# A change to a kernel

A Trainium2 kernel in raw Bass. Each change is traced through the code before it is run; then its result is given, and at the end why.

## The inputs

From the reference program:

~~~python
D_MODEL = 2048
BATCH = 1
SEQ = 256
DEPTH = 1
HEAD_DIM = 128
MIX_WIDTH = D_MODEL
A_WIDTH = MIX_WIDTH // 2
B_WIDTH = MIX_WIDTH - A_WIDTH
A_HEADS = A_WIDTH // HEAD_DIM
B_SUB_DIM = HEAD_DIM // 2
B_HEADS = B_WIDTH // (2 * B_SUB_DIM)
B_VDIM = 2 * B_SUB_DIM
IN_WIDTH = 3 * A_WIDTH + 3 * B_WIDTH
D_FF = 5632
ROPE_THETA = 500000.0
ROPE_FRACTION = 4
DILATED_PATTERNS = ((128, 1), (512, 4), (2048, 16))
Q_BLOCK = 128
EPS = 1e-6
kernel_name = "hybrid_dilated_diff_macaron_block"
_drawn_inputs = setup_inputs
def setup_inputs(seed: int = 0) -> dict:
    key = jax.random.key(seed)
    ks = jax.random.split(key, 20)
    f32 = jnp.float32
    def nrm(k, shape, scale):
        return jax.random.normal(k, shape, f32) * scale
    def gain(k, shape):
        return 1.0 + 0.02 * jax.random.normal(k, shape, f32)
    return {
        "x": jax.random.normal(ks[0], (BATCH, SEQ, D_MODEL), f32),
        "ffn1_norm": gain(ks[1], (DEPTH, D_MODEL)),
        "ffn1_w_in": nrm(ks[2], (DEPTH, D_MODEL, 2 * D_FF), D_MODEL ** -0.5),
        "ffn1_w_out": nrm(ks[3], (DEPTH, D_FF, D_MODEL), D_FF ** -0.5),
        "mix_norm": gain(ks[4], (DEPTH, D_MODEL)),
        "w_in": nrm(ks[5], (DEPTH, D_MODEL, IN_WIDTH), D_MODEL ** -0.5),
        "a_q_norm": gain(ks[6], (DEPTH, HEAD_DIM)),
        "a_k_norm": gain(ks[7], (DEPTH, HEAD_DIM)),
        "b_q_norm": gain(ks[8], (DEPTH, B_SUB_DIM)),
        "b_k_norm": gain(ks[9], (DEPTH, B_SUB_DIM)),
        "lambda_q1": nrm(ks[10], (DEPTH, B_SUB_DIM), 0.1),
        "lambda_k1": nrm(ks[11], (DEPTH, B_SUB_DIM), 0.1),
        "lambda_q2": nrm(ks[12], (DEPTH, B_SUB_DIM), 0.1),
        "lambda_k2": nrm(ks[13], (DEPTH, B_SUB_DIM), 0.1),
        "a_out_norm": gain(ks[14], (DEPTH, HEAD_DIM)),
        "b_out_norm": gain(ks[15], (DEPTH, B_VDIM)),
        "w_out": nrm(ks[16], (DEPTH, MIX_WIDTH, D_MODEL), MIX_WIDTH ** -0.5),
        "ffn2_norm": gain(ks[17], (DEPTH, D_MODEL)),
        "ffn2_w_in": nrm(ks[18], (DEPTH, D_MODEL, 2 * D_FF), D_MODEL ** -0.5),
        "ffn2_w_out": nrm(ks[19], (DEPTH, D_FF, D_MODEL), D_FF ** -0.5),
    }
def setup_inputs(seed=0):
    import zlib
    import numpy as np
    out = dict(_drawn_inputs(seed))
    spreads = {}
    factors = {'ffn1_norm': 4.724,
     'a_q_norm': 5.378,
     'a_k_norm': 5.477,
     'b_q_norm': 6.316,
     'b_k_norm': 5.483,
     'lambda_q1': 200.0,
     'a_out_norm': 99.676,
     'b_out_norm': 123.568,
     'ffn2_norm': 26.12,
     'lambda_q2': 59.568,
     'lambda_k2': 26.12}
    for name, (base, spread) in spreads.items():
        noise = np.random.default_rng([zlib.crc32(name.encode()), seed]).standard_normal(out[name].shape)
        drawn = base * np.exp(spread * noise) if base else spread * noise
        out[name] = __import__('jax').numpy.asarray(drawn.astype(out[name].dtype))
    for name, factor in factors.items():
        out[name] = (out[name] * factor).astype(out[name].dtype)
    return out
~~~

## The kernel

This version passes the check below. Parts that the changes do not touch are left out, as marked.

~~~python
from contextlib import ExitStack
import numpy as np
import concourse.bass as bass
from concourse import mybir
ALU = mybir.AluOpType
ACT = mybir.ActivationFunctionType
F32 = mybir.dt.float32
F32R = mybir.dt.float32r
I32 = mybir.dt.int32
AX_X = mybir.AxisListType.X
P = 128
SEQ = 256
TT = SEQ // P
# ... lines 14 to 17 left out
NC = 512
KT = 4
KD = D // P
# ... lines 21 to 29 left out
RAW = 4
RING = 4
UK = 2
PARTS_D = [KT] * (KD // KT)
# ... lines 34 to 38 left out
KS = 5
K_PLAIN = KD - 2 * KS
IN_LOOPS = FFN_ITERS - 1
IN_FIRST = 16
G0, G1, U0, U1, B11, B12, B21, B22, T1 = range(9)
# ... lines 44 to 48 left out
IN_SUMS = 5
# ... lines 50 to 59 left out
IN_ORDER = [unit for i in range(IN_LOOPS) for unit in loop_units(i)]
# ... lines 61 to 63 left out
LAST = {}
for v, (i, name, _, _, _) in enumerate(IN_ORDER):
    FIRST.setdefault((i, name), v)
    LAST[i, name] = v
# ... lines 68 to 79 left out
LONG_RAW = ((0, 0, 0), (0, 2, 0), (2, 0, 0), (TSLOT, 0, 1), (2, 2, 0), (1, 2, 0), (TSLOT, 0, 3), (1, 0, 2), (3, 0, 0),
            (3, 2, 0), (2, 0, 0), (0, 2, 4), (2, 2, 0), (3, 0, 0), (3, 2, 0))
SHORT_RAW = LONG_RAW[:X3] + ((3, 0, 0), (TSLOT, 0, 4), (3, 2, 0))
PERIODS = ((0, 0, (3, 4)), (0, 1, (6, 7)), (0, 2, (9, 10)), (1, 0, (0, 1)), (1, 1, (3,)), (1, 2, (4,)), (1, 3, (6,)))
N_LONG = 4
OUT_ENDS = OUT_FIRST + N_LONG * LONG + (len(PERIODS) - N_LONG) * SHORT
OUT_UNITS = OUT_ENDS + 8
END_SLOTS = (2, 0, 1, 3)
OUT_LANDED = [2 + len(PERIODS)] * 2 + [2 + len(PERIODS) + N_LONG] * 2
SUMS = IN_SUMS * IN_LOOPS + 4 * len(PERIODS)
# ... lines 90 to 93 left out
def out_source(v):
    if v < OUT_FIRST:
        return v // 2, v % 2 * UK, 1, 0
    if v >= OUT_ENDS:
        slot = END_SLOTS[(v - OUT_ENDS) // 2]
# ... lines 99 to 101 left out
    slot, k0, made = (LONG_RAW if m < N_LONG else SHORT_RAW)[w]
# ... lines 103 to 110 left out
UNIT = np.cumsum([0, UNITS_IN, OUT_UNITS, 2 * GROUPS * SEG, 8 * len(PARTS_D), UNITS_IN, OUT_UNITS]).tolist()
READS = np.cumsum([[0, 0, 0], [1, 0, 0], [2, 2, 0], [6, 6, 0], [1, 2, 1], [1, 0, 0], [2, 2, 0]], axis=0).tolist()
IN1, OUT1, QKV, PROJ, IN2, OUT2 = range(6)
# ... lines 114 to 136 left out
def hybrid_layer_kernel(nc, x, ffn1_norm, ffn1_w_in, ffn1_w_out, mix_norm, w_in, a_q_norm, a_k_norm, b_q_norm,
# ... lines 138 to 143 left out
    with ExitStack() as ctx:
# ... lines 145 to 161 left out
        h_hi = sb("h_hi", [P, KD, SEQ], F32R)
        h_lo = sb("h_lo", [P, KD, SEQ], F32R)
        w_hi = sb("w_hi", [P, RING, UK, NC], F32R)
        w_lo = sb("w_lo", [P, RING, UK, NC], F32R)
# ... lines 166 to 173 left out
        with ExitStack() as loaded:
            w_raw = sb("w_raw", [P, RAW, KT, NC], F32, loaded)
        with ExitStack() as sums:
            sb("w_plain", [P, RAW - 1, KT, NC], F32, sums)
            t_1 = sb("t_1", [P, KS, NC], F32, sums)
            b_11 = sb("b_11", [P, KS, NC], F32, sums)
            b_12 = sb("b_12", [P, KS, NC], F32, sums)
            b_21 = sb("b_21", [P, KS, NC], F32, sums)
            b_22 = sb("b_22", [P, KS, NC], F32, sums)
            s_hi = sb("s_hi", [P, 4, KT, P], F32R, sums)
            act_raw = sb("act_raw", [P, IN_LOOPS * KT, SEQ], F32, sums)
        sb("w_room", [P, RAW, KT, NC])
# ... lines 186 to 188 left out
        wide = act_raw[:, 0:2 * KS, :]
        s_raw = act_raw[:, 2 * KS:4 * KS, :].rearrange("p a s -> p (a s)").rearrange("p (f k s) -> p f k s", k=KS, s=P)
# ... lines 191 to 221 left out
        acc = [ctx.enter_context(nc.psum_tensor(f"acc{i}", [P, TT, NC], F32)) for i in range(2)]
        turn = [ctx.enter_context(nc.psum_tensor(f"turn{i}", [P, TT * NC], F32)) for i in range(2)]
# ... lines 224 to 230 left out
        banks = acc + [turn[1][:, :].rearrange("p (t n) -> p t n", n=NC)]
# ... lines 232 to 258 left out
        raw_landed = [sem(f"raw_landed{i}") for i in range(RAW)]
        hi_ready = sem("hi_ready")
        lo_ready = sem("lo_ready")
# ... lines 262 to 277 left out
        sum_ready = sem("sum_ready")
# ... lines 279 to 309 left out
        first_half = sem("first_half")
# ... lines 311 to 321 left out
        def in_raw(piece):
            if piece < B11:
                k0 = UK if piece == U1 else 0
                return w_raw[:, PIECE_SLOT[piece], k0:k0 + PIECE_K[piece][1], :]
            return {B11: b_11, B12: b_12, B21: b_21, B22: b_22, T1: t_1}[piece][:, :, :]
# ... lines 327 to 332 left out
        def tail():
            return [(SEG * (GROUPS - 1) + i, sum(TAIL[:i]), count) for i, count in enumerate(TAIL)]
# ... lines 335 to 337 left out
        def _(sp):
            def load(src, col, k0, count, slot, freed=None):
                if freed is not None:
                    sp.wait_ge(lo_ready, freed)
                sp.dma_start(w_raw[:, slot % RAW, 0:count, :],
                             src[:, k0:k0 + count, bass.ds(col, NC)]).then_inc(raw_landed[slot % RAW], 16)
            def load_chunk(src, col, parts, stage, p0, first=0, last=None):
                for j in range(first, len(parts) if last is None else last):
                    load(src, col, sum(parts[:j]), parts[j], j, 2 * (p0 + j - RAW + 1) + UNIT[stage])
            def load_first(src, s_in, first=0, last=2 * len(PARTS_D)):
                for n in range(first, last):
                    load(src, n // len(PARTS_D) * FF, n % len(PARTS_D) * KT, KT, n, UNIT[s_in] + 2 * (n - RAW + 1))
            def load_in(src, s_in, i, piece, freed=None):
                if freed is not None:
                    sp.wait_ge(lo_ready, UNIT[s_in] + IN_FIRST + freed + 1)
                elif piece < B11:
                    sp.wait_ge(lo_ready, UNIT[s_in] + 2 * (PIECE_SLOT[piece] + len(PARTS_D) + 1))
                elif s_in == IN2:
                    sp.wait_ge(units_used, UNIT[s_in])
                col = (i + 1) * NC + (piece in (U0, U1, B12, B22)) * FF
                if piece < B11:
                    k0, count = PIECE_K[piece]
                    landed = up_landed if piece == U1 else raw_landed[PIECE_SLOT[piece]]
                else:
                    k0, count = K_PLAIN + (KS if piece in (B21, B22) else 0), KS
                    landed = block_landed[piece - B11]
                sp.dma_start(in_raw(piece), src[:, k0:k0 + count, col:col + NC]).then_inc(landed, 16)
            def load_loop(src, s_in, i):
                later = i + 1 < IN_LOOPS
                if later:
                    load_in(src, s_in, i + 1, B11, LAST[i, "P1"])
                if i:
                    load_in(src, s_in, i, U1, LAST[i - 1, "UA"])
                    load_in(src, s_in, i, U0, LAST[i - 1, "UC"])
                if later:
                    for piece, user in ((B12, "P7"), (B22, "P3"), (G0, "GB"), (G1, "GC"), (B21, "P4")):
                        load_in(src, s_in, i + 1, piece, LAST[i, user])
# ... lines 375 to 382 stand in the diff
                down = tiled(w2)
                for slot, user in ((0, "GB"), (1, "UA"), (2, "UC"), (3, "P4")):
                    load(down, slot // 2 * NC, slot % 2 * KT, KT, slot,
                         UNIT[s_in] + IN_FIRST + LAST[IN_LOOPS - 1, user] + 1)
                for m, (p, g, js) in enumerate(PERIODS[:N_LONG]):
                    at, prev = UNIT[s_out] + period_at(m), UNIT[s_out] + period_at(m) - LONG
                    a, b, j = 2 * p * NC, (2 * p + 1) * NC, S_BLOCKS[g] * KT
                    load(down, a, j, KT, 0, prev + Q4 + 1 if m else UNIT[s_out] + 2)
# ... lines 391 to 395 left out
                if gain is not None:
                    sp.wait_ge(act_ready, ROUNDS)
                    sp.wait_ge(s_raw_ready, S_GROUPS)
                    sp.dma_start(gain_row[:, :], gain.to_broadcast([P, D])).then_inc(gain_landed, 16)
# ... lines 400 to 406 left out
                for m in range(N_LONG, len(PERIODS)):
# ... lines 408 to 412 left out
                    sp.wait_ge(sum_ready, SUMS * n + IN_SUMS * IN_LOOPS + 4 * (m + 1))
# ... lines 414 to 416 left out
            gate_up1 = tiled(ffn1_w_in)
            half = NC // 2
            sp.dma_start(x_sb[:, :, 0:half], x_dram[:, :, 0:half]).then_inc(x_half_landed, 16)
            sp.dma_start(w_raw[:, 0, 0:UK, :], gate_up1[:, 0:UK, 0:NC]).then_inc(w_half_landed[0], 16)
            sp.dma_start(x_sb[:, :, half:NC], x_dram[:, :, half:NC]).then_inc(x_landed[0], 16)
            sp.dma_start(w_raw[:, 0, UK:KT, :], gate_up1[:, UK:KT, 0:NC]).then_inc(raw_landed[0], 16)
            for c in range(1, 4):
                cols = slice(c * NC, (c + 1) * NC)
                sp.dma_start(x_sb[:, :, cols], x_dram[:, :, cols]).then_inc(x_landed[c], 16)
                if c == 1:
                    sp.dma_start(w_raw[:, 1, 0:UK, :], gate_up1[:, KT:KT + UK, 0:NC]).then_inc(w_half_landed[1], 16)
                    sp.dma_start(w_raw[:, 1, UK:KT, :], gate_up1[:, KT + UK:2 * KT, 0:NC]).then_inc(raw_landed[1], 16)
# ... lines 429 to 441 stand in the diff
                sp.dma_start(dst, gain.to_broadcast([P, gain.shape[1]])).then_inc(const_landed, 16)
            for n, gain in enumerate((a_q_norm, a_k_norm)):
                sp.dma_start(gain_col[:, n:n + 1], gain.rearrange("o d -> d o")).then_inc(const_landed, 16)
            for n, gain in enumerate((b_q_norm, b_k_norm)):
                for c in range(2):
                    sp.dma_start(gain_col[SUB * c:SUB * (c + 1), TT + n:TT + n + 1],
                                 gain.rearrange("o d -> d o")).then_inc(const_landed, 16)
            for n, vec in enumerate((lambda_q1, lambda_k1, lambda_q2, lambda_k2)):
                sp.dma_start(lam_in[:, n, :], vec.to_broadcast([P, SUB])).then_inc(const_landed, 16)
            for piece in (G1, U1, U0):
                load_in(gate_up1, IN1, 0, piece)
            ffn(ffn1_w_in, ffn1_w_out, IN1, OUT1, mix_norm)
            qkv_w = tiled(w_in)
            for g in range(GROUPS):
                base = (GROUP_AT[g] // 2) * 3 * (D // 2) + (GROUP_AT[g] % 2) * NC
                for kind in range(3):
                    if g == 0 and kind == 0:
                        for slot, units in ((0, 4), (1, 6), (2, 6), (3, 8)):
                            load(qkv_w, base, KT * slot, KT, slot, UNIT[OUT1] + OUT_ENDS + units)
                    else:
                        load_chunk(qkv_w, base + kind * (D // 2), PARTS_D, QKV, SEG * g + 4 * kind)
                if g == 0:
                    sp.wait_ge(units_used, UNIT[QKV])
                    sp.dma_start(mask[:, :, :], consts[:, P:P + TT * SEQ]
                                 .rearrange("p (t s) -> p t s", t=TT)).then_inc(mask_landed, 16)
            sp.wait_ge(rows_ready, ROWS[R_MIX] - UNREADY)
            sp.dma_start(gain_row[:, :], ffn2_norm.to_broadcast([P, D])).then_inc(gain_landed, 16)
            proj_w = tiled(w_out)
            for n, (c, j) in enumerate(PROJ_ORDER):
                load(proj_w, c * NC, GROUP_AT[j] * KT, KT, n, 2 * (n - RAW + 1) + UNIT[PROJ])
            ffn(ffn2_w_in, ffn2_w_out, IN2, OUT2, None)
            for c in range(3):
                wait_read(sp, OUT2, c)
                sp.dma_start(out_dram[:, :, c * NC:(c + 1) * NC],
                             x_sb[:, :, c * NC:(c + 1) * NC]).then_inc(stored, 16)
            for t in range(TT):
                sp.wait_ge(last_rows, t + 1)
                sp.dma_start(out_dram[:, t, 3 * NC:4 * NC], x_sb[:, t, 3 * NC:4 * NC]).then_inc(stored, 16)
            sp.wait_ge(stored, 80)
# ... lines 481 to 498 stand in the diff
                    if split is not None and v % 2 == 0:
                        pe.wait_ge(turn_split, splits(split + v // 2 + 1))
                    k0, count = unit_k(parts, v)
                    unit(u0 + v, k0, count, lhs, bank, (v == 0,) * TT, (v == 2 * len(parts) - 1,) * TT)
            def bank_wait(stage, b, uses):
                if not isinstance(uses, int) or READS[stage][b] + uses:
                    pe.wait_ge(bank_free[b], uses + READS[stage][b])
            def turn_rows(r, buf, split, pair=None, copied=None):
# ... lines 507 to 512 left out
                for k in range(4):
                    for t in range(TT):
                        mm = nc.tensor.transpose(turn4[pair][:, k, t * P:(t + 1) * P],
                                                 rows[:, buf, t, k * P:(k + 1) * P], ident)
                mm.then_inc(rows_turned, 1)
            def turn_x(c, pair, ks):
                for k in ks:
                    for t in range(TT):
                        at = c * NC + k * P
                        mm = nc.tensor.transpose(turn4[pair][:, k, t * P:(t + 1) * P], x_sb[:, t, at:at + P], ident)
                return mm
            def turn_norm(c, split):
                pe.wait_ge(x_landed[c], 16)
                if split:
                    pe.wait_ge(turn_split, split)
                turn_x(c, xg_at[c], range(4)).then_inc(rows_turned, 1)
# ... lines 529 to 559 stand in the diff
                return lambda k: tuple(a[:, k0 + k, t * P:(t + 1) * P] for a in h)
            def sum_of(n):
                def part(k):
                    if k < KT:
                        return s_hi[:, n - 1, k, :], s_lo[:, n - 1, k, :]
                    return s_hi_more[:, n - 1, :], s_lo_more[:, n - 1, :]
                return part
            def early_pass(v, w, lhs, kks, start=False):
                for kk in kks:
                    k = UK * v + kk
                    for t in range(TT):
                        mm = nc.tensor.matmul(acc[0][:, t, :], lhs[:, k, t * P:(t + 1) * P], w[:, v, kk, :],
                                              start=start and kk == 0, stop=False)
                return mm
            def early_unit(v, split, count):
                pe.wait_ge(hi_ready, v + 1)
                early_pass(v, w_hi, h_hi, range(UK))
                pe.wait_ge(split, count)
                early_pass(v, w_hi, h_lo, range(UK))
                pe.wait_ge(lo_ready, v + 1)
                early_pass(v, w_lo, h_hi, range(UK)).then_inc(units_used, 1)
            def first_unit():
                pe.wait_ge(half_hi, 1)
                pe.wait_ge(first_hi, 1)
                early_pass(0, w_hi, h_hi, range(1), True)
                pe.wait_ge(x_landed[0], 16)
                turn_x(0, xg_at[0], range(2, 4)).then_inc(rows_turned, 1)
                pe.wait_ge(hi_ready, 1)
                early_pass(0, w_hi, h_hi, range(1, UK))
                pe.wait_ge(half_split, 1)
                early_pass(0, w_hi, h_lo, range(UK))
                pe.wait_ge(first_split, 1)
                early_pass(0, w_lo, h_hi, range(1))
                pe.wait_ge(lo_ready, 1)
                early_pass(0, w_lo, h_hi, range(1, UK)).then_inc(units_used, 1)
            def hidden_first(s_in, r0):
                u0 = UNIT[s_in]
                bank_wait(s_in, 0, 0)
                if s_in == IN1:
# ... lines 599 to 615 left out
            def hidden(s_in, i, r0, n):
                done = IN_LOOPS * n + i
                up = i > 0
                if i == 0 and s_in == IN2:
# ... lines 620 to 633 left out
                form(s_in, i, "P2", block_of(1, 0), banks[0][:, 0, :], False, False)
                turn_rows(r0 + i, 0, splits(r0), None, r0 + i)
                form(s_in, i, "P6", sum_of(2), partial[0], False, True)
                pe.wait_ge(turn_hi, r0 + i + 1)
                form(s_in, i, "P7", sum_of(3), product[6], True, True)
                pe.wait_ge(c12_seeded, done + 1)
                form(s_in, i, "P3", sum_of(4), banks[1][:, 0, :], False, False)
                pe.wait_ge(u3_seeded, done + 1)
                for name in ("GA", "GB", "GC"):
                    plain_unit(s_in, i, name, 0)
                form(s_in, i, "P4", block_of(1, 1), banks[0][:, 1, :], False, True)
            def hidden_last(s_in, n):
                pe.wait_ge(c22_seeded, IN_LOOPS * (n + 1))
# ... lines 647 to 659 stand in the diff
                return tuple(a[:, k0:k0 + UK, t * P:(t + 1) * P] for a in act)
            def out_sum(g, f):
                return tuple(a[:, 4 * g + f - 1, :].rearrange("p (k s) -> p k s", s=P) for a in h)
            def period(s_out, n, m):
                p, g, js = PERIODS[m]
                u0 = UNIT[s_out] + period_at(m)
                j = S_BLOCKS[g]
                begin, end = g == 0, m in (N_LONG - 2, len(PERIODS) - 1)
                opens, closes = m == N_LONG - 1, m == N_LONG - 2
                rounds = ROUNDS * n + 1
                def plain(w, jj, half, bank, start=False, stop=(False, False)):
                    unit(u0 + w, KT * jj + UK * half, UK, act, bank, (False, start), stop)
# ... lines 672 to 680 left out
                out_form(u0 + Q2, out_block(j, 1, 0), banks[0][:, 0, :], opens, False)
# ... lines 682 to 692 left out
                out_form(u0 + Q3, out_sum(g, 4), banks[1][:, 0, :], opens, False)
# ... lines 694 to 697 left out
                if m >= N_LONG:
                    plain(X3, js[0], 0, 1)
                    out_form(u0 + SHORT_Q4, out_block(j, 1, 1), banks[0][:, 1, :], False, False)
# ... lines 701 to 707 left out
                out_form(u0 + Q4, out_block(j, 1, 1), banks[0][:, 1, :], False, closes)
# ... lines 709 to 737 left out
            def turn_qk(u):
# ... lines 739 to 742 left out
                for a in range(2):
                    for t in range(TT):
                        mm = nc.tensor.transpose(qk_turn[:, a, t * P:(t + 1) * P],
                                                 qkv[:, g % 2, a, t, n * HD:(n + 1) * HD], ident)
                mm.then_inc(qk_turned, 1)
            def scores(u):
# ... lines 749 to 753 left out
                for c in range(subs):
                    part = slice(c * width, (c + 1) * width)
                    for t in range(TT):
                        mm = nc.tensor.matmul(score[:, c, t, :], qk_t[part, 0, t * P:(t + 1) * P],
                                              qk_t[part, 1, :], start=True, stop=True)
                mm.then_inc(scored, 1)
            def turn_weights(u):
                pe.wait_ge(weights_ready, u + 1)
                src = weights if u < B_HEADS else probs[:, 0]
                for kt in range(TT):
                    for t in range(TT):
                        mm = nc.tensor.transpose(w_turn[:, kt, t * P:(t + 1) * P],
                                                 src[:, t, kt * P:(kt + 1) * P], ident)
                mm.then_inc(w_turned, 1)
            def values(u):
# ... lines 769 to 773 left out
                for t in range(TT):
                    for kt in range(TT):
                        mm = nc.tensor.matmul(head_acc[:, t, :], w_t[:, kt, t * P:(t + 1) * P],
                                              qkv[:, g % 2, 2, kt, n * HD:(n + 1) * HD],
                                              start=kt == 0, stop=kt == TT - 1)
                mm.then_inc(head_done, 1)
            def attention_step(s):
# ... lines 781 to 793 left out
                if turned_at(s):
# ... lines 795 to 797 left out
                    for k in range(4):
                        for t in range(TT):
                            mm = nc.tensor.transpose(turn4[0][:, k, t * P:(t + 1) * P],
                                                     rows[:, g % 2, t, k * P:(k + 1) * P], ident)
                    mm.then_inc(rows_turned, 1)
            def project(n):
                c, j = PROJ_ORDER[n // 2]
                v = 2 * j + n % 2
                bank, before = place(PROJ, c)
                if v == 0 and bank < 2:
                    bank_wait(PROJ, bank, before)
# ... lines 809 to 813 left out
                unit(UNIT[PROJ] + n, k0, count, (mix_hi, mix_lo), bank, (v == 0,) * TT, (v == UNITS_D - 1,) * TT)
# ... lines 815 to 824 left out
            ffn(IN1, OUT1, ROWS[R_FFN1], 0, False)
# ... lines 826 to 845 left out
            ffn(IN2, OUT2, ROWS[R_FFN2], 1, True)
        @block.scalar
        def _(act):
            def split_hi(stage, first, last, parts):
                for v in range(first, last):
                    u = UNIT[stage] + v
                    count = unit_k(parts, v % (2 * len(parts)))[1]
                    slot = v // 2 % RAW
                    act.wait_ge(raw_landed[slot], (LANDED[stage][slot] + v // 2 // RAW + 1) * 16)
                    if u >= RING:
                        act.wait_ge(units_used, u - RING + 1)
                    k0 = v % 2 * UK
                    nc.scalar.activation(w_hi[:, u % RING, 0:count, :], w_raw[:, slot, k0:k0 + count, :],
                                         ACT.Copy).then_inc(hi_ready, 1)
            def split_in_hi(s_in, n, first, last):
                for v in range(first, last):
                    i, name, piece, k0, count = IN_ORDER[v]
                    u = UNIT[s_in] + IN_FIRST + v
                    sums, done = SUMS * n + IN_SUMS * i, IN_LOOPS * n + i + 1
                    if name == "P5":
                        act.wait_ge(sum_ready, sums + 1)
                    elif name == "P7":
                        act.wait_ge(sum_ready, sums + (3 if k0 else 2))
                    elif name == "P6":
                        act.wait_ge(sum_ready, sums + (5 if k0 else 4))
                    elif name == "P4":
                        act.wait_ge(full_sum_landed[1 if k0 else 0], 16 * done)
                    elif piece == U1:
                        act.wait_ge(up_landed, 16 * done)
                    elif piece < B11:
                        act.wait_ge(raw_landed[PIECE_SLOT[piece]], (LANDED[s_in][PIECE_SLOT[piece]] + 2 + i + 1) * 16)
                    else:
                        act.wait_ge(block_landed[piece - B11], 16 * done)
                    act.wait_ge(units_used, u - RING + 1)
                    nc.scalar.activation(w_hi[:, u % RING, 0:count, :], in_raw(piece)[:, k0:k0 + count, :],
                                         ACT.Copy).then_inc(hi_ready, 1)
            def split_out_hi(s_out, n, first, last):
                for v in range(first, last):
                    u = UNIT[s_out] + v
                    slot, k0, landed, made = out_source(v)
                    if made:
                        act.wait_ge(sum_ready, SUMS * n + IN_SUMS * IN_LOOPS + made)
                    else:
                        act.wait_ge(raw_landed[slot], (LANDED[s_out][slot] + landed) * 16)
                    act.wait_ge(units_used, u - RING + 1)
                    src = t_raw if slot == TSLOT else w_raw[:, slot, k0:k0 + UK, :]
                    nc.scalar.activation(w_hi[:, u % RING, :, :], src, ACT.Copy).then_inc(hi_ready, 1)
# ... lines 893 to 895 left out
            def scale_hi(c, ks, done):
                for k in ks:
                    s = nc.scalar.activation(h_hi[:, 4 * c + k, :], turn4[xg_at[c]][:, k, :], ACT.Copy,
# ... lines 899 to 910 left out
            def seed_p1(s_in, n, i):
# ... lines 912 to 915 left out
                act.wait_ge(units_used, UNIT[s_in] + IN_FIRST + LAST[i, "P1"] + 1)
                nc.scalar.activation(acc[0][:, 0, :], partial[0], ACT.Copy).then_inc(p1_seeded, 1)
            def copy_u2(s_in, n, i):
                act.wait_ge(units_used, UNIT[s_in] + IN_FIRST + LAST[i, "P6"] + 1)
# ... lines 920 to 936 left out
            def round_sums(n, g):
                act.wait_ge(s_raw_ready, S_GROUPS * n + 2 + g)
                nc.scalar.activation(h_hi[:, 4 * g:4 * g + 4, :], s_out_rows, ACT.Copy).then_inc(s_hi_ready, 1)
            def copy_m1(s_out, n, p, m):
                if p:
                    act.wait_ge(s_ready, S_GROUPS * (n + 1))
                else:
                    act.wait_ge(sum_ready, SUMS * n + IN_SUMS * IN_LOOPS + 4 * (m + 1))
                act.wait_ge(units_used, UNIT[s_out] + period_at(m) + Q1 + 1)
                nc.scalar.activation(rows[:, p, 0, :], product[1], ACT.Copy).then_inc(m1_copied, 1)
            def silu(s_in, n, i):
                act.wait_ge(units_used, UNIT[s_in] + IN_FIRST + LAST[i, "P4"] + 1)
# ... lines 949 to 1151 left out
            nc.scalar.activation(w_hi[:, 0, 0, :], w_raw[:, 0, 0, :], ACT.Copy).then_inc(first_hi, 1)
            nc.scalar.activation(w_hi[:, 0, 1, :], w_raw[:, 0, 1, :], ACT.Copy).then_inc(hi_ready, 1)
            act.wait_ge(rows_turned, 1)
            scale_hi(0, range(2, 4), turn_hi)
            split_hi(IN1, 1, 2, PARTS_D)
# ... lines 1157 to 1159 left out
            nc.scalar.activation(w_hi[:, 2, :, :], w_raw[:, 1, 0:UK, :], ACT.Copy).then_inc(hi_ready, 1)
            split_hi(IN1, 3, 4, PARTS_D)
# ... lines 1162 to 1165 left out
            split_hi(IN1, 4, 5, PARTS_D)
            scale_norm(2)
            ffn(IN1, OUT1, ROWS[R_FFN1], 0, lambda: act.wait_ge(x_landed[3], 16), False)
            for g in range(GROUPS):
                for j in range(SEG):
# ... lines 1171 to 1180 left out
                    if g == 0 and j == 1:
                        turn_split_hi(ROWS[R_NORMX] + 3, h_hi, 12, xg_at[3])
# ... lines 1183 to 1191 left out
            for v in range(sum(TAIL) + 4, 2 * len(PROJ_ORDER) + 4):
# ... lines 1193 to 1196 left out
                if v - 4 in XG_TURN:
                    c = XG_TURN[v - 4]
                    turn_split_hi(ROWS[R_NORM2] + c, h_hi, 4 * c, 0)
            ffn(IN2, OUT2, ROWS[R_FFN2], 1, lambda: wait_read(act, PROJ, 3), True)
        @block.vector
        def _(dve):
# ... lines 1203 to 1207 left out
            def split_lo(stage, first, last, parts):
                for v in range(first, last):
                    count = unit_k(parts, v % (2 * len(parts)))[1]
                    dve.wait_ge(hi_ready, UNIT[stage] + v + 1)
                    k0 = v % 2 * UK
                    slot = (UNIT[stage] + v) % RING
                    nc.vector.tensor_tensor(w_lo[:, slot, 0:count, :], w_raw[:, v // 2 % RAW, k0:k0 + count, :],
                                            w_hi[:, slot, 0:count, :].bitcast(F32),
                                            ALU.subtract).then_inc(lo_ready, 1)
            def split_in_lo(s_in, first, last):
                for v in range(first, last):
                    _, _, piece, k0, count = IN_ORDER[v]
                    u = UNIT[s_in] + IN_FIRST + v
                    dve.wait_ge(hi_ready, u + 1)
                    nc.vector.tensor_tensor(w_lo[:, u % RING, 0:count, :], in_raw(piece)[:, k0:k0 + count, :],
                                            w_hi[:, u % RING, 0:count, :].bitcast(F32), ALU.subtract).then_inc(lo_ready, 1)
            def split_out_lo(s_out, first, last):
                for v in range(first, last):
                    u = UNIT[s_out] + v
                    slot, k0, _, _ = out_source(v)
                    dve.wait_ge(hi_ready, u + 1)
                    src = t_raw if slot == TSLOT else w_raw[:, slot, k0:k0 + UK, :]
                    nc.vector.tensor_tensor(w_lo[:, u % RING, :, :], src, w_hi[:, u % RING, :, :].bitcast(F32),
                                            ALU.subtract).then_inc(lo_ready, 1)
            def weight_sum(o, a, b, op):
                nc.vector.tensor_tensor(o, a, b, op).then_inc(sum_ready, 1)
# ... lines 1234 to 1238 left out
            def scale_lo(c, ks, done):
                for k in ks:
                    at = 4 * c + k
                    s = nc.vector.scalar_tensor_tensor(h_lo[:, at, :], turn4[xg_at[c]][:, k, :], norm_col[:, at:at + 1],
                                                       h_hi[:, at, :].bitcast(F32), ALU.mult, ALU.subtract)
# ... lines 1244 to 1247 left out
            def inverse_root(y, src, width, done=None, count=0):
# ... lines 1249 to 1253 left out
                for step in range(3):
                    link(nc.vector.tensor_tensor(square, y, y, ALU.mult))
                    link(nc.vector.scalar_tensor_tensor(square, square, -0.5, mean, ALU.mult, ALU.mult))
                    last = nc.vector.scalar_tensor_tensor(y, square, 1.5, y, ALU.add, ALU.mult)
                    if step < 2 or done is None:
                        link(last)
                    else:
                        last.then_inc(done, 1)
# ... lines 1262 to 1285 left out
            def first_sum(s_in, n, i):
                done = IN_LOOPS * n + i
                dve.wait_ge(lo_ready, UNIT[s_in] + IN_FIRST + (LAST[i - 1, "P6"] + 1 if i else 0))
                dve.wait_ge(block_landed[B11 - B11], 16 * (done + 1))
                dve.wait_ge(block_landed[B12 - B11], 16 * (done + 1))
# ... lines 1291 to 1294 left out
            def third_sum(n, i, k0, k1):
                dve.wait_ge(block_landed[B22 - B11], 16 * (IN_LOOPS * n + i + 1))
                dve.wait_ge(sum_ready, SUMS * n + IN_SUMS * i + 1)
                weight_sum(b_12[:, k0:k1, :], b_22[:, k0:k1, :], b_12[:, k0:k1, :], ALU.add)
            def second_sum(s_in, i, k0, k1):
                dve.wait_ge(lo_ready, UNIT[s_in] + IN_FIRST + LAST[i, "P5"] + 1)
# ... lines 1301 to 1306 left out
            def make_u3(s_in, n, i):
                dve.wait_ge(units_used, UNIT[s_in] + IN_FIRST + LAST[i, "P7"] + 1)
# ... lines 1309 to 1313 left out
            def gate(s_in, n, i):
                dve.wait_ge(units_used, UNIT[s_in] + IN_FIRST + LAST[i, "UC"] + 1)
# ... lines 1316 to 1318 left out
            def hidden(s_in, i, n):
                if i:
                    split_in_lo(s_in, LAST[i - 1, "P4"] + 1, FIRST[i - 1, "UA"])
                    third_sum(n, i, 0, UK)
                    split_in_lo(s_in, FIRST[i - 1, "UA"], LAST[i - 1, "UA"] + 1)
                    third_sum(n, i, UK, KS)
                else:
                    third_sum(n, i, 0, UK)
                    split_in_lo(s_in, LAST[i, "P1"] + 1, FIRST[i, "P5"] + 1)
                    third_sum(n, i, UK, KS)
                split_in_lo(s_in, FIRST[i, "P5"] + (i == 0), LAST[i, "P5"] + 2)
                second_sum(s_in, i, 0, UK)
                split_in_lo(s_in, LAST[i, "P5"] + 2, LAST[i, "P5"] + 3)
                second_sum(s_in, i, UK, KS)
                if i:
                    split_in_lo(s_in, LAST[i, "P5"] + 3, LAST[i - 1, "UC"] + 4)
                    gate(s_in, n, i - 1)
                    split_in_lo(s_in, LAST[i - 1, "UC"] + 4, LAST[i, "P6"] + 4)
# ... lines 1337 to 1345 stand in the diff
                split_in_lo(s_in, FIRST[i, "P4"], LAST[i, "P4"] + 1)
            def hidden_last(s_in, s_out, n):
                i = IN_LOOPS - 1
                split_in_lo(s_in, FIRST[i, "UA"], FIRST[i, "UC"])
                round_act(n, 0)
                split_in_lo(s_in, FIRST[i, "UC"], LAST[i, "UC"] + 1)
                split_out_lo(s_out, 0, 3)
                gate(s_in, n, i)
                round_act(n, 1)
                split_out_lo(s_out, 3, 4)
            def activation_wide(first, last):
                to, k = slice(KS * first, KS * last), slice(K_PLAIN + KS * first, K_PLAIN + KS * last)
                link(nc.vector.tensor_tensor(wide[:, to, :], h_hi[:, k, :].bitcast(F32), h_lo[:, k, :].bitcast(F32),
                                             ALU.add))
                return [wide[:, KS * half:KS * (half + 1), t * P:(t + 1) * P] for half in range(2) for t in range(TT)]
# ... lines 1361 to 1379 left out
            def split_out_sums(n, g):
                dve.wait_ge(s_hi_ready, S_GROUPS * n + 2 + g)
                k = slice(4 * g, 4 * g + 4)
                nc.vector.tensor_tensor(h_lo[:, k, :], s_out_rows, h_hi[:, k, :].bitcast(F32),
# ... lines 1384 to 1389 left out
            def update_x(stage, c, units):
                dve.wait_ge(units_used, UNIT[stage] + units)
                bank = place(stage, c)[0]
                for t in range(TT):
                    o = x_sb[:, t, c * NC:(c + 1) * NC]
                    by = 1.0 if stage == PROJ else half_rstd[:, t:t + 1]
                    s = nc.vector.scalar_tensor_tensor(o, banks[bank][:, t, :], by, o, ALU.mult, ALU.add)
                s.then_inc(bank_free[bank], 1)
                wait_read(dve, stage, c)
            def ffn(s_in, s_out, r0, n, final):
                if n == 0:
# ... lines 1401 to 1403 left out
                    dve.wait_ge(turn_split, 3)
                    activation_wide(0, 1)
                    split_lo(s_in, 7, 8, PARTS_D)
                    dve.wait_ge(turn_split, 4)
                    blocks = activation_wide(1, 2)
                    split_lo(s_in, 8, 10, PARTS_D)
                    signed_sums(s_raw, *blocks)
                    split_lo(s_in, 10, 11, PARTS_D)
# ... lines 1412 to 1418 stand in the diff
                    norm_factor(2 * n)
                    split_lo(s_in, 8, 10, PARTS_D)
                    blocks = activation_wide(0, 2)
                    split_lo(s_in, 10, 11, PARTS_D)
                    signed_sums(s_raw, *blocks)
# ... lines 1424 to 1436 stand in the diff
                bank = place(stage, c)[0]
                for t in range(TT):
                    if t == 0:
                        dve.wait_ge(first_half, 1)
                    else:
                        dve.wait_ge(units_used, UNIT[stage] + OUT_UNITS)
                    o = x_sb[:, t, c * NC:(c + 1) * NC]
                    nc.vector.scalar_tensor_tensor(o, banks[bank][:, t, :], half_rstd[:, t:t + 1], o,
                                                   ALU.mult, ALU.add).then_inc(last_rows, 1)
            def begin_products(s_out, n, m, x1):
                u0, at = period_at(m), UNIT[s_out] + period_at(m)
                made = SUMS * n + IN_SUMS * IN_LOOPS + 4 * m
# ... lines 1449 to 1452 left out
                if m > N_LONG:
                    dve.wait_ge(lo_ready, at - SHORT + SHORT_Q4 + 1)
# ... lines 1455 to 1461 left out
                dve.wait_ge(sum_ready, made + 1)
                weight_sum(b_12, b_22, b_12, ALU.subtract)
                dve.wait_ge(lo_ready, at + Q5 + 1)
                weight_sum(t_raw, b_22, t_raw, ALU.subtract)
                split_out_lo(s_out, u0 + Q3, u0 + X3)
                dve.wait_ge(sum_ready, made + 3)
            def long_period(s_out, n, m, x1, x5, x6, x7, x8):
# ... lines 1469 to 1471 left out
                dve.wait_ge(lo_ready, at + Q2 + 1)
# ... lines 1473 to 1482 left out
            def short_period(s_out, n, m):
                u0, at = period_at(m), UNIT[s_out] + period_at(m)
                begin_products(s_out, n, m, nothing)
                dve.wait_ge(lo_ready, at + Q6 + 1)
# ... lines 1487 to 1490 left out
            def down(s_out, r0, n, final):
                r = r0 + FFN_ITERS
                done = 8 * n
                def add_m6(p, m):
# ... lines 1495 to 1499 left out
                    if p:
                        dve.wait_ge(lo_ready, u0 + SHORT_Q4 + 1)
# ... lines 1502 to 1550 left out
                if not final:
# ... lines 1552 to 1556 left out
                    turn_split_lo(r, h_hi, h_lo, 0, xg_at[0])
                    split_out_lo(s_out, OUT_ENDS + 5, OUT_ENDS + 7)
                    turn_split_lo(r + 1, h_hi, h_lo, 4, xg_at[1])
# ... lines 1560 to 1563 left out
                    turn_split_lo(r + 2, h_hi, h_lo, 8, xg_at[2])
# ... lines 1565 to 1572 left out
            def lambda_sums():
                dve.wait_ge(const_landed, 16 * 17)
                pairs = lam_in[:, :, :].rearrange("p (n two) d -> p n two d", two=2)
                link(nc.vector.tensor_tensor(lam_prod[:, :, :], pairs[:, :, 0, :], pairs[:, :, 1, :], ALU.mult))
                nc.vector.tensor_reduce(lam[:, 0:2], lam_prod[:, :, :], AX_X, ALU.add).then_inc(lam_sums, 1)
                link(nc.vector.tensor_scalar(g_bo, g_bo, 1.0 - LAMBDA_INIT, None, ALU.mult))
# ... lines 1579 to 1631 left out
            def norm_heads(g, first=0, last=HEADS_C):
                dve.wait_ge(head_copied, HEADS_C * g + last)
                inverse_root(head_rstd[:, TT * first:TT * last], head_ss[:, TT * first:TT * last], HD)
                for n in range(first, last):
# ... lines 1636 to 1640 left out
                if last == HEADS_C:
# ... lines 1642 to 1664 left out
            nc.vector.tensor_tensor(w_lo[:, 0, 0, :], w_raw[:, 0, 0, :], w_hi[:, 0, 0, :].bitcast(F32),
                                    ALU.subtract).then_inc(first_split, 1)
            dve.wait_ge(hi_ready, 1)
            nc.vector.tensor_tensor(w_lo[:, 0, 1, :], w_raw[:, 0, 1, :], w_hi[:, 0, 1, :].bitcast(F32),
                                    ALU.subtract).then_inc(lo_ready, 1)
            dve.wait_ge(turn_hi, 1)
            scale_lo(0, range(2, 4), turn_split)
            split_lo(IN1, 1, 2, PARTS_D)
# ... lines 1673 to 1720 left out
        def _(pool):
# ... lines 1722 to 1726 left out
            def full_sums(s_in, n):
                for i in range(IN_LOOPS):
                    pool.wait_ge(lo_ready, UNIT[s_in] + IN_FIRST + LAST[i, "P2"] + 1)
                    pool.wait_ge(sum_ready, SUMS * n + IN_SUMS * (i + 1))
# ... lines 1731 to 1784 left out
~~~

## The check

Each version is built for the chip and then run in the instruction-level simulator with its race detector on. The run must end, and the outputs must be finite and agree with the reference within bounds. A version can fail by a data race, a semaphore race, a deadlock, NaN or inf, wrong values, a read of memory that it has not written, or a refusal by the build. The simulator fills memory that was never written with NaN and refuses most reads of bytes that still belong to an earlier tile.

## Change 1, to the kernel above

~~~diff
--- before.py
+++ after.py
@@ -375,8 +375,11 @@
             def ffn(w1, w2, s_in, s_out, gain):
                 gate_up = tiled(w1)
                 if s_in == IN2:
-                    load_first(gate_up, s_in)
-                    for piece in (B11, B12, B22, B21, G0, G1, U1, U0):
+                    load_first(gate_up, s_in, 0, RAW + 2)
+                    for piece in (B11, B12, B22, B21):
+                        load_in(gate_up, s_in, 0, piece)
+                    load_first(gate_up, s_in, RAW + 2)
+                    for piece in (G0, G1, U1, U0):
                         load_in(gate_up, s_in, 0, piece)
                 for i in range(IN_LOOPS):
                     load_loop(gate_up, s_in, i)
@@ -429,13 +432,12 @@
                 else:
                     load(gate_up1, 0, KT * c, KT, c)
             load_first(gate_up1, IN1, RAW, RAW + 2)
-            for piece in (B11, B12):
+            load_in(gate_up1, IN1, 0, B11)
+            load_first(gate_up1, IN1, RAW + 2, RAW + 3)
+            load_in(gate_up1, IN1, 0, B12)
+            load_first(gate_up1, IN1, RAW + 3)
+            for piece in (B22, B21, G0):
                 load_in(gate_up1, IN1, 0, piece)
-            load_first(gate_up1, IN1, RAW + 2, RAW + 3)
-            for piece in (B22, B21):
-                load_in(gate_up1, IN1, 0, piece)
-            load_first(gate_up1, IN1, RAW + 3)
-            load_in(gate_up1, IN1, 0, G0)
             sp.dma_start(cst[:, P:P + N_ROPE], consts[:, P + TT * SEQ:N_CONST]).then_inc(const_landed, 16)
             for gain, dst in ((a_q_norm, g_aq), (a_k_norm, g_ak), (a_out_norm, g_ao), (b_out_norm, g_bo),
                               (b_q_norm, g_bq), (b_k_norm, g_bk)):
@@ -481,18 +483,20 @@
         @block.tensor
         def _(pe):
             def unit(u, k0, count, lhs, bank, first, last, halves=False):
-                pe.wait_ge(lo_ready, u + 1)
                 slot = u % RING
+                pe.wait_ge(hi_ready, u + 1)
                 for kk in range(count):
                     for t in range(TT):
-                        hi, lo = (a[:, k0 + kk, t * P:(t + 1) * P] for a in lhs)
-                        o = banks[bank][:, t, :]
-                        nc.tensor.matmul(o, hi, w_hi[:, slot, kk, :], start=first[t] and kk == 0, stop=False)
-                        nc.tensor.matmul(o, hi, w_lo[:, slot, kk, :], start=False, stop=False)
-                        mm = nc.tensor.matmul(o, lo, w_hi[:, slot, kk, :], start=False,
-                                              stop=last[t] and kk == count - 1)
-                        if halves and kk == count - 1 and t == 0:
-                            mm.then_inc(first_half, 1)
+                        for n, a in enumerate(lhs):
+                            nc.tensor.matmul(banks[bank][:, t, :], a[:, k0 + kk, t * P:(t + 1) * P], w_hi[:, slot, kk, :],
+                                             start=first[t] and kk == 0 and n == 0, stop=False)
+                pe.wait_ge(lo_ready, u + 1)
+                for t in range(TT):
+                    for kk in range(count):
+                        mm = nc.tensor.matmul(banks[bank][:, t, :], lhs[0][:, k0 + kk, t * P:(t + 1) * P],
+                                              w_lo[:, slot, kk, :], start=False, stop=last[t] and kk == count - 1)
+                    if halves and t == 0:
+                        mm.then_inc(first_half, 1)
                 mm.then_inc(units_used, 1)
             def chunk(parts, u0, vs, lhs, bank, split=None):
                 for v in vs:
@@ -529,31 +533,35 @@
             h, act = (h_hi, h_lo), (act_hi, act_lo)
             def plain_unit(s_in, i, name, bank, stop=False):
                 u = UNIT[s_in] + IN_FIRST + FIRST[i, name]
-                pe.wait_ge(lo_ready, u + 1)
                 slot = u % RING
                 k0 = PLAIN[name][3]
+                pe.wait_ge(hi_ready, u + 1)
                 for kk in range(UK):
                     for t in range(TT):
-                        hi, lo = (a[:, k0 + kk, t * P:(t + 1) * P] for a in h)
-                        o = banks[bank][:, t, :]
-                        nc.tensor.matmul(o, hi, w_hi[:, slot, kk, :], start=False, stop=False, skip_group_check=True)
-                        nc.tensor.matmul(o, hi, w_lo[:, slot, kk, :], start=False, stop=False, skip_group_check=True)
-                        mm = nc.tensor.matmul(o, lo, w_hi[:, slot, kk, :], start=False, stop=stop and kk == UK - 1,
+                        for a in h:
+                            nc.tensor.matmul(banks[bank][:, t, :], a[:, k0 + kk, t * P:(t + 1) * P], w_hi[:, slot, kk, :],
+                                             start=False, stop=False, skip_group_check=True)
+                pe.wait_ge(lo_ready, u + 1)
+                for kk in range(UK):
+                    for t in range(TT):
+                        mm = nc.tensor.matmul(banks[bank][:, t, :], h_hi[:, k0 + kk, t * P:(t + 1) * P],
+                                              w_lo[:, slot, kk, :], start=False, stop=stop and kk == UK - 1,
                                               skip_group_check=True)
                 mm.then_inc(units_used, 1)
             def form(s_in, i, name, lhs, o, start, stop):
                 for v in range(FIRST[i, name], LAST[i, name] + 1):
                     u = UNIT[s_in] + IN_FIRST + v
-                    pe.wait_ge(lo_ready, u + 1)
                     slot = u % RING
                     k0, count = IN_ORDER[v][3:]
+                    pe.wait_ge(hi_ready, u + 1)
                     for kk in range(count):
-                        hi, lo = lhs(k0 + kk)
-                        last = stop and k0 + kk == KS - 1
-                        nc.tensor.matmul(o, hi, w_hi[:, slot, kk, :], start=start and k0 + kk == 0, stop=False,
-                                         skip_group_check=True)
-                        nc.tensor.matmul(o, hi, w_lo[:, slot, kk, :], start=False, stop=False, skip_group_check=True)
-                        mm = nc.tensor.matmul(o, lo, w_hi[:, slot, kk, :], start=False, stop=last, skip_group_check=True)
+                        for n, a in enumerate(lhs(k0 + kk)):
+                            nc.tensor.matmul(o, a, w_hi[:, slot, kk, :], start=start and k0 + kk == 0 and n == 0,
+                                             stop=False, skip_group_check=True)
+                    pe.wait_ge(lo_ready, u + 1)
+                    for kk in range(count):
+                        mm = nc.tensor.matmul(o, lhs(k0 + kk)[0], w_lo[:, slot, kk, :], start=False,
+                                              stop=stop and k0 + kk == KS - 1, skip_group_check=True)
                     mm.then_inc(units_used, 1)
             def block_of(half, t):
                 k0 = K_PLAIN + half * KS
@@ -647,13 +655,14 @@
                 for name in ("UA", "UB", "UC"):
                     plain_unit(s_in, IN_LOOPS - 1, name, 1, name == "UC")
             def out_form(u, lhs, o, start, stop):
+                slot = u % RING
+                pe.wait_ge(hi_ready, u + 1)
+                for kk in range(UK):
+                    for n, a in enumerate(lhs):
+                        nc.tensor.matmul(o, a[:, kk, :], w_hi[:, slot, kk, :], start=start and kk == 0 and n == 0, stop=False)
                 pe.wait_ge(lo_ready, u + 1)
-                slot = u % RING
                 for kk in range(UK):
-                    hi, lo = (a[:, kk, :] for a in lhs)
-                    nc.tensor.matmul(o, hi, w_hi[:, slot, kk, :], start=start and kk == 0, stop=False)
-                    nc.tensor.matmul(o, hi, w_lo[:, slot, kk, :], start=False, stop=False)
-                    mm = nc.tensor.matmul(o, lo, w_hi[:, slot, kk, :], start=False, stop=stop and kk == UK - 1)
+                    mm = nc.tensor.matmul(o, lhs[0][:, kk, :], w_lo[:, slot, kk, :], start=False, stop=stop and kk == UK - 1)
                 mm.then_inc(units_used, 1)
             def out_block(j, half, t):
                 k0 = KT * j + UK * half
@@ -1337,9 +1346,9 @@
                 else:
                     split_in_lo(s_in, LAST[i, "P5"] + 3, LAST[i, "P6"] + 4)
                 seed_c12(n, i)
-                split_in_lo(s_in, LAST[i, "P6"] + 4, LAST[i, "P7"] + 4)
+                split_in_lo(s_in, LAST[i, "P6"] + 4, LAST[i, "P7"] + 3)
                 make_u3(s_in, n, i)
-                split_in_lo(s_in, LAST[i, "P7"] + 4, LAST[i, "GC"] + 1)
+                split_in_lo(s_in, LAST[i, "P7"] + 3, LAST[i, "GC"] + 1)
                 seed_c22(n, i)
                 if i + 1 < IN_LOOPS:
                     first_sum(s_in, n, i + 1)
@@ -1412,7 +1421,6 @@
                     norm_factor(2 * n)
                     split_lo(s_in, 11, 16, PARTS_D)
                     split_sums(n)
-                    lambda_sums()
                 else:
                     split_lo(s_in, 4, 8, PARTS_D)
                     turn_split_lo(r0 - 1, h_hi, h_lo, 12, 0)
@@ -1424,13 +1432,15 @@
                     split_lo(s_in, 11, 12, PARTS_D)
                     split_sums(n)
                     split_lo(s_in, 12, 16, PARTS_D)
+                split_in_lo(s_in, 0, 3)
                 first_sum(s_in, n, 0)
-                split_in_lo(s_in, 0, 3)
                 dve.wait_ge(bank_free[0], READS[s_in][0] + 1)
                 dve.wait_ge(units_used, UNIT[s_in] + 2 * UNITS_D)
                 nc.vector.tensor_tensor(rows[:, 0, :, :], acc[1][:, :, :], rows[:, 0, :, :], ALU.mult).then_inc(rows_ready, 1)
                 for i in range(IN_LOOPS):
                     hidden(s_in, i, n)
+                    if n == 0 and i == 0:
+                        lambda_sums()
                 hidden_last(s_in, s_out, n)
                 down(s_out, r0, n, final)
             def last_update(stage, c):
~~~

### Trace

1. The hunks in order.
   - SP `ffn`, IN2: the blocks B11, B12, B22, B21 load after `load_first` trips 0 to 5 and before trips 6 and 7. Touches `w_raw`, `b_*`, `raw_landed`, `block_landed`.
   - SP, IN1 start: B12 moves behind trip 6; B22 and B21 move behind trip 7.
   - PE `unit`, `plain_unit`, `form`, `out_form`: the `w_hi` products go under `hi_ready`, then the `w_lo` products under `lo_ready`. Touches the `acc` and `turn` banks, `units_used`, `first_half`.
   - DVE `hidden`: `make_u3` is issued one unit earlier.
   - DVE `ffn`: `lambda_sums()` leaves the IN1 prologue and goes after `hidden(…, 0, 0)`.
   - DVE `ffn`: `split_in_lo(s_in, 0, 3)` now precedes `first_sum(s_in, n, 0)`. Touches `b_11`, `b_12`, the sums, `lo_ready`, `sum_ready`.

2. Load order in IN2. KD = 16, so PARTS_D has 4 parts and `load_first` covers n = 0 to 7. Trip n waits `lo_ready` at UNIT + 2*(n-3): n = 5 needs 4, n = 6 needs 6, n = 7 needs 8. The blocks wait `units_used >= UNIT[IN2]`, meaning every PROJ unit is done. All PROJ loads are issued earlier on SP, so the wait needs nothing that stands behind it. Trips 6 and 7 wait for units 0 to 7, whose data comes from slots already issued. No cycle shows here.

3. Load order in IN1. B11 follows n = 5; B12 follows n = 6 (`lo_ready` 6); B22, B21 and G0 follow n = 7 (`lo_ready` 8). With `freed` None and IN1, the block loads have no wait, exactly as they had none earlier. DVE needs B11 and B12 only in `first_sum`, after `split_lo(s_in, 11, 16, PARTS_D)`. G0 to U0 wait `2 * (PIECE_SLOT[piece] + 5)`, at most 16 for a slot of 3 or less. Since IN_FIRST = 16, no cycle is visible.

4. Weight ring under the PE split. Does a `w_hi` slot get rewritten too early? ACT waits `units_used >= u - RING + 1` before writing slot u % 4, and `units_used` is attached to the last matmul, a `w_lo` one. PE matmuls complete in program order by the Trainium skill's TensorE page, so all reads of both rings precede it. DVE writes `w_lo` after `hi_ready >= u + 1`, which is behind ACT's wait. The ring holds.

5. Accumulation under the split. In `unit`, `start` is set at kk = 0, n = 0 for each t; every later product of that t follows with `start=False`. `stop` lands on the last `w_lo` product of each t. In `form`, `start` needs k0 + kk == 0 and n == 0, so it comes once. The outputs and the sums are the same apart from order. `first_half` is raised after all t = 0 products, since its `w_hi` products were issued earlier. It closes.

6. Stationary operand order under the split. `a` now includes `h_lo`, `s_lo` or `act_lo`, read after only `hi_ready`. DVE writes these halves. `chunk` still has `pe.wait_ge(turn_split, …)` for h. For `s_lo`, `act_lo` and the out sums the covering PE waits would be in the lines left out. No finding rests on them.

7. Seeds. P3 waits `c12_seeded`, GA to GC wait `u3_seeded`, and `hidden_last` waits `c22_seeded`; these are explicit and stand ahead of the new `hi_ready` waits.

8. `make_u3` waits `units_used` through LAST P7. DVE has by then issued `split_in_lo` up to LAST P7 + 2, so the P7 units can complete. ACT can run up to RING ahead. No deadlock arises from it.

9. `lambda_sums` waits `const_landed` 16 * 17. SP issues the constants after G0, whose wait is at most `lo_ready` 16, which DVE reaches before IN units. Moving it later removes no supplier. Its results are raised through `lam_sums` as before.

10. The swap around `first_sum`. IN_ORDER begins with P1: `hidden(i=0)` goes on with `split_in_lo(s_in, LAST[i, "P1"] + 1, …)` directly after units 0 to 2, so LAST[0, "P1"] = 2. P1 splits block B11: KS = 5 in counts of 2, 2, 1. `first_sum` waits `block_landed[B11 - B11]` and `block_landed[B12 - B11]`, so its inputs are `b_11` and `b_12`; the exact sum is in lines 1291 to 1294. A wait on B11's landing has no use unless the sum reads `b_11`.

11. Who rewrites `b_11`? In `load_loop` with i = 0 the first statement is `load_in(src, s_in, i + 1, B11, LAST[i, "P1"])`. IN_LOOPS is more than 1, as FF / NC = 5632 / 512 = 11 columns give 10 loops. With `freed` = 2, the only wait is `sp.wait_ge(lo_ready, UNIT[s_in] + IN_FIRST + freed + 1)`, or UNIT + 19. The DMA then writes `b_11` whole, through `in_raw(B11)`.

12. Does UNIT + 19 still cover `first_sum`'s read? Formerly DVE issued `first_sum`, then the splits of units 0, 1, 2, so the nineteenth increment came behind the sum on the DVE queue. Now the three splits come first. The third raises `lo_ready` to UNIT + 19 and `first_sum` follows. SP may issue the column-1 B11 load at once, while DVE has still to read column 0's `b_11`. No printed wait of SP between these includes `sum_ready`. `first_sum`'s own waits (`lo_ready` at UNIT + 16, `block_landed` 16 for each block) do not hold the DMA back either.

13. Could an earlier SP instruction delay that load past the sum? Before `load_loop(…, 0)` stand the loads of G1, U1 and U0 with `lo_ready` of 16 at most, and constants without waits. In IN2 the same holds, with UNIT[IN2] as base. None waits on `first_sum`. Whether the DVE read wins in time does not matter, because no semaphore orders it before the DMA write; the race detector judges order. A late DMA would leave right values but the pair is still unordered.

14. Later trips. `first_sum(s_in, n, i + 1)` is issued inside `hidden(i)`, before P4's splits; P1 of i + 1 follows P4 in DVE order. There the sum still precedes the increment that frees `b_11`. Only trip 0 of each FFN is exposed. `b_12` is safe: its reload waits for P7, whose splits follow the sum.

15. Forecast. The unordered pair is `first_sum`'s read of `b_11` on DVE against SP's DMA of column 1 into `b_11`, released by `lo_ready` = UNIT[IN1] + 19. It is first exposed in IN1 and present on every schedule. Deadlock and accumulation faults were not found. Possible lost cover for `s_lo` or `act_lo` would be the same kind of failure. A data race is expected.

Verdict before the run: it fails with a data race (chance of passing: 5 in 100).

### Result

The version failed with a data race.

~~~text
RaceCondition: Single-core race (core 0)
WRITE(b_11) without proper synchronization with prior op READ(b_11) which is DVE instruction #59, but this WRITE is only synchronized with DVE instructions through #58. The current op is SDMA packets on HWDGE queue of SP (qSPDynamicHW) engines 0,1,2,3,4,5,6,7,8,9,10,11,12,13,14,15 (#40 on engine 0).
Prior Instruction I-14803 : DVE TensorTensor wait:S[block_landed1]>=16 out=[dt.float32@t_1_set:[[2560, 128], [1, 2560]]] in=[dt.float32@b_12_set:[[2560, 128], [1, 2560]], dt.float32@b_11_set:[[2560, 128], [1, 2560]]] op=AluOpType.add  update:S[sum_ready]++1
Current Instruction I-101 :  SP DMACopy wait:S[lo_ready]>=19 out=[dt.float32@b_11_set:[[2560, 128], [512, 5], [1, 512]]] in=[dt.float32@in_ffn1_w_in_set+8651776:[[11264, 128], [1441792, 5], [1, 512]]] queue=qSPDynamicHW mode=Copy oob_is_err=True cce_op=AluOpType.bypass single_packet=False ant_dge_precooked=True  update:S[block_landed0]+=16
~~~

## Trying a fix

Steps 11, 12 and 15 found it: DVE #59, I-14803, is the read of `b_11` in `first_sum`; I-101 is the reload, whose `lo_ready` wait for 19 reaches only #58, the third P1 split. SP additionally needs `sum_ready`, which keeps the new DVE order.

~~~diff
--- before.py
+++ after.py
@@ -366,4 +366,5 @@
                 later = i + 1 < IN_LOOPS
                 if later:
+                    sp.wait_ge(sum_ready, SUMS * (s_in == IN2) + IN_SUMS * i + 1)
                     load_in(src, s_in, i + 1, B11, LAST[i, "P1"])
                 if i:
~~~

The reload of `b_11` now follows the column's first sum as well as its three splits. The sum needs only blocks loaded earlier on SP, so no cycle is expected; for later columns the count has already been reached. `third_sum` waits for the same count, so its increment is ordered. The remaining risk is a second race hidden by the first, where PE now reads activations or banks under `hi_ready` and the neighbouring waits are left out. Chance of passing: 77 in 100.

The patched version passed the check.

The run, in the simulator and not on a chip, confirms that the reload's extra wait removes the race in both FFNs. It cures the fault and keeps P1's splits ahead of trip 0's sum. "needs only blocks loaded earlier on SP" omits the sum's `lo_ready` wait. In later trips the added wait holds nothing back: SP's load of B21 just before it waits for P4's splits, which follow that sum on DVE. The other hunks were not tested alone.

## Why change 1 failed

The deciding rule is in the code and the message: the wait that frees a buffer must cover every reader of it. Before the change, DVE queue order put the sum ahead of P1's splits, so the splits' count covered both readers.

A chip can be harmed. By the Trainium skill's DMA page, HWDGE delivers its first byte in about 0.6 µs, while its VectorE formula gives (2560 + 151) / 0.96, about 2.8 µs, for the sum. Loop trip 1's weights could enter trip 0's sum.

The trace in hindsight. Step 12 decided it.

Step 3 is false in "DVE needs B11 and B12 only in `first_sum`": `split_in_lo(s_in, 0, 3)` also reads `b_11` on DVE, and `third_sum` reads `b_12`.

Step 10 inferred the sum's operands from its waits, since its lines are left out; the message confirms `b_12` and `b_11`. Step 11's ten loops rest on an unprinted `FFN_ITERS`. Step 12 says column 0 and column 1, and step 15 column 1, where they mean loop trips 0 and 1: `col = (i + 1) * NC` makes these the column blocks at 512 and 1024, and the message's offset 8651776 is 6 * 128 * 11264 + 1024.

Step 6 left open the cover for the low halves under the PE split. The patched version keeps that split and passes, so the checker finds no fault there; this settles the doubt of steps 6 and 15 only for the simulator.

To carry over. When work on an engine is moved behind an instruction whose increment frees a buffer, check every wait on that count: the load it releases may overwrite a buffer that the moved work still uses. Test the first loop trip separately, because its order can differ from the later trips.
